# Third staging place for expert weights, with the scratch layout and early loads rearranged around it

A Trainium2 kernel in raw Bass, reviewed for correctness before it was run.

## The reference

~~~python
import math
import jax, jax.numpy as jnp
from jax import lax
import numpy as np
D_MODEL = 1024
BATCH = 1
SEQ = 256
DEPTH = 1
POOL_WINDOWS = (2, 4, 8, 16)
POOL_GROUPS = len(POOL_WINDOWS)
POOL_GROUP_W = 128
POOL_W = POOL_GROUPS * POOL_GROUP_W
GDN_HEADS = 8
GDN_DK = 128
GDN_DV = 128
GDN_W = GDN_HEADS * GDN_DK
GDN_CONV = 4
GDN_CHUNK = 64
N_BRANCH = 2
IN_SPLITS = (POOL_W,
             POOL_W + 3 * GDN_W,
             POOL_W + 4 * GDN_W,
             POOL_W + 4 * GDN_W + GDN_HEADS,
             POOL_W + 4 * GDN_W + 2 * GDN_HEADS)
IN_W = POOL_W + 4 * GDN_W + 2 * GDN_HEADS + N_BRANCH * D_MODEL
N_EXPERTS = 32
TOP_K = 4
EXPERT_HIDDEN = D_MODEL
SWIGLU_LIMIT = 7.0
SWIGLU_ALPHA = 1.702
MOE_BLOCK = 128
RMS_EPS = 1e-6
ADA_INIT_SCALE = 0.5
kernel_name = "hybrid_pool_gdn_moe_adaln"
def rmsnorm(x, g):
    xf = x.astype(jnp.float32)
    y = xf * lax.rsqrt(jnp.mean(xf * xf, axis=-1, keepdims=True) + RMS_EPS)
    return (y * g.astype(jnp.float32)).astype(x.dtype)
def l2norm(x):
    xf = x.astype(jnp.float32)
    return xf * lax.rsqrt(jnp.sum(xf * xf, axis=-1, keepdims=True) + RMS_EPS)
def multiscale_pool(u, pool_w, pool_scale):
    b, s, _ = u.shape
    uf = u.astype(jnp.float32)
    cs = jnp.cumsum(uf, axis=1)
    count = jnp.arange(1, s + 1, dtype=jnp.float32)[None, :, None]
    outs = []
    for gi, w in enumerate(POOL_WINDOWS):
        sl = slice(gi * POOL_GROUP_W, (gi + 1) * POOL_GROUP_W)
        cg = cs[..., sl]
        lag = jnp.pad(cg, ((0, 0), (w, 0), (0, 0)))[:, :s]
        mean = (cg - lag) / jnp.minimum(count, float(w))
        outs.append(mean - uf[..., sl])
    pooled = jnp.stack(outs, axis=2)
    y = jnp.einsum('bsgc,gcd->bsgd', pooled, pool_w.astype(jnp.float32)).reshape(b, s, POOL_W)
    return (y * pool_scale.astype(jnp.float32)).astype(u.dtype)
def gated_delta_rule_chunked(q, k, v, g, beta):
    b, h, s, dk = q.shape
    dv = v.shape[-1]
    nc = s // GDN_CHUNK
    q = q * (dk ** -0.5)
    q, k, v = (t.reshape(b, h, nc, GDN_CHUNK, t.shape[-1]) for t in (q, k, v))
    beta = beta.reshape(b, h, nc, GDN_CHUNK)
    g = jnp.cumsum(g.reshape(b, h, nc, GDN_CHUNK), axis=-1)
    idx = jnp.arange(GDN_CHUNK)
    causal = idx[:, None] >= idx[None, :]
    strict = idx[:, None] > idx[None, :]
    gdiff = g[..., :, None] - g[..., None, :]
    decay = jnp.where(causal, jnp.exp(jnp.where(causal, gdiff, 0.0)), 0.0)
    k_beta = k * beta[..., None]
    kk = jnp.einsum('bhnik,bhnjk->bhnij', k_beta, k) * decay
    lhs = jnp.where(strict, kk, 0.0) + jnp.eye(GDN_CHUNK, dtype=kk.dtype)
    rhs = jnp.concatenate([v * beta[..., None], k_beta * jnp.exp(g)[..., None]], axis=-1)
    sol = lax.linalg.triangular_solve(lhs, rhs, left_side=True, lower=True)
    u, w = sol[..., :dv], sol[..., dv:]
    attn_intra = jnp.einsum('bhnik,bhnjk->bhnij', q, k) * decay
    q_dec = q * jnp.exp(g)[..., None]
    g_last = g[..., -1]
    k_dec = k * jnp.exp(g_last[..., None] - g)[..., None]
    def step(state, inp):
        q_i, k_i, u_i, w_i, a_i, gl_i = inp
        v_new = u_i - jnp.einsum('bhck,bhkv->bhcv', w_i, state)
        o = jnp.einsum('bhck,bhkv->bhcv', q_i, state) + jnp.einsum('bhij,bhjv->bhiv', a_i, v_new)
        state = state * jnp.exp(gl_i)[..., None, None] + jnp.einsum('bhck,bhcv->bhkv', k_i, v_new)
        return state, o
    mv = lambda t: jnp.moveaxis(t, 2, 0)
    s0 = jnp.zeros((b, h, dk, dv), jnp.float32)
    _, o = lax.scan(step, s0, (mv(q_dec), mv(k_dec), mv(u), mv(w), mv(attn_intra), mv(g_last)))
    return jnp.moveaxis(o, 0, 2).reshape(b, h, s, dv)
def hybrid_mixer(h, w_in, conv_w, pool_w, pool_scale, a_log, dt_bias, gdn_norm_g,
                 w_pool_out, w_gdn_out, w_out):
    b, s, _ = h.shape
    proj = h @ w_in
    u_pool, qkv, z, beta_in, a_in, gate_in = jnp.split(proj, IN_SPLITS, axis=-1)
    y_pool = multiscale_pool(u_pool, pool_w, pool_scale)
    qkv = lax.conv_general_dilated(qkv, conv_w[:, None, :].astype(qkv.dtype), window_strides=(1,),
                                   padding=[(GDN_CONV - 1, 0)],
                                   dimension_numbers=('NWC', 'WIO', 'NWC'),
                                   feature_group_count=qkv.shape[-1])
    qkv = jax.nn.silu(qkv)
    q, k, v = jnp.split(qkv, 3, axis=-1)
    heads = lambda t: jnp.transpose(t.reshape(b, s, GDN_HEADS, -1), (0, 2, 1, 3))
    q = heads(l2norm(q.reshape(b, s, GDN_HEADS, GDN_DK)).reshape(b, s, GDN_W))
    k = heads(l2norm(k.reshape(b, s, GDN_HEADS, GDN_DK)).reshape(b, s, GDN_W))
    v = heads(v.astype(jnp.float32))
    beta = jnp.transpose(jax.nn.sigmoid(beta_in.astype(jnp.float32)), (0, 2, 1))
    g = -jnp.exp(a_log.astype(jnp.float32)) * jax.nn.softplus(a_in.astype(jnp.float32) + dt_bias.astype(jnp.float32))
    g = jnp.transpose(g, (0, 2, 1))
    o = gated_delta_rule_chunked(q, k, v, g, beta)
    o = jnp.transpose(o, (0, 2, 1, 3))
    o = rmsnorm(o, gdn_norm_g) * jax.nn.silu(z.astype(jnp.float32)).reshape(b, s, GDN_HEADS, GDN_DV)
    y_gdn = o.reshape(b, s, GDN_W).astype(h.dtype)
    gates = jax.nn.sigmoid(gate_in.astype(jnp.float32)).reshape(b, s, N_BRANCH, D_MODEL).astype(h.dtype)
    y = gates[:, :, 0] * (y_pool @ w_pool_out) + gates[:, :, 1] * (y_gdn @ w_gdn_out)
    return y @ w_out
def moe_ffn(h, router_w, router_b, w1, b1, w2, b2):
    b, s, d = h.shape
    t = b * s
    tk = t * TOP_K
    xt = h.reshape(t, d)
    logits = (xt @ router_w + router_b).astype(jnp.float32)
    top_val, top_idx = lax.top_k(logits, TOP_K)
    comb = jax.nn.softmax(top_val, axis=-1)
    flat_e = top_idx.reshape(tk)
    order = jnp.argsort(flat_e)
    e_sorted = flat_e[order]
    tok_sorted = (order // TOP_K).astype(jnp.int32)
    w_sorted = comb.reshape(tk)[order]
    sizes = jnp.bincount(flat_e, length=N_EXPERTS)
    padded = ((sizes + MOE_BLOCK - 1) // MOE_BLOCK) * MOE_BLOCK
    start = jnp.cumsum(sizes) - sizes
    pend = jnp.cumsum(padded)
    pstart = pend - padded
    dest = pstart[e_sorted] + (jnp.arange(tk) - start[e_sorted])
    n_blocks = -(-tk // MOE_BLOCK) + N_EXPERTS
    buf_tok = jnp.full((n_blocks * MOE_BLOCK,), t, jnp.int32).at[dest].set(tok_sorted)
    buf_w = jnp.zeros((n_blocks * MOE_BLOCK,), jnp.float32).at[dest].set(w_sorted)
    blk_e = jnp.minimum(jnp.searchsorted(pend, jnp.arange(n_blocks) * MOE_BLOCK, side='right'),
                        N_EXPERTS - 1)
    xpad = jnp.concatenate([xt, jnp.zeros((1, d), xt.dtype)], axis=0)
    def expert_block(args):
        tok_b, e = args
        xb = xpad[tok_b]
        hu = xb @ w1[e] + b1[e]
        x_glu = jnp.minimum(hu[:, 0::2], SWIGLU_LIMIT)
        x_lin = jnp.clip(hu[:, 1::2], -SWIGLU_LIMIT, SWIGLU_LIMIT)
        act = x_glu * jax.nn.sigmoid(SWIGLU_ALPHA * x_glu) * (x_lin + 1.0)
        return act @ w2[e] + b2[e]
    ys = lax.map(expert_block, (buf_tok.reshape(n_blocks, MOE_BLOCK), blk_e))
    ys = ys.reshape(n_blocks * MOE_BLOCK, d) * buf_w[:, None].astype(ys.dtype)
    out = jax.ops.segment_sum(ys, buf_tok, num_segments=t + 1)[:t]
    return out.reshape(b, s, d)
def setup_inputs(seed: int = 0) -> dict:
    key = jax.random.key(seed)
    ks = jax.random.split(key, 26)
    L, D = DEPTH, D_MODEL
    nrm = lambda k, shape: jax.random.normal(k, shape, jnp.float32)
    fan = lambda k, shape, fan_in: nrm(k, shape) * fan_in ** -0.5
    dt = jnp.exp(jax.random.uniform(ks[11], (L, GDN_HEADS), jnp.float32,
                                    minval=math.log(1e-3), maxval=math.log(1e-1)))
    return {
        "x": nrm(ks[0], (BATCH, SEQ, D)),
        "c": nrm(ks[1], (BATCH, D)),
        "ada_w": fan(ks[2], (L, D, 6 * D), D) * ADA_INIT_SCALE,
        "ada_b": 0.01 * nrm(ks[3], (L, 6 * D)),
        "norm_mix_g": 1.0 + 0.05 * nrm(ks[4], (L, D)),
        "norm_ffn_g": 1.0 + 0.05 * nrm(ks[5], (L, D)),
        "w_in": fan(ks[6], (L, D, IN_W), D),
        "conv_w": fan(ks[7], (L, GDN_CONV, 3 * GDN_W), GDN_CONV),
        "pool_w": fan(ks[8], (L, POOL_GROUPS, POOL_GROUP_W, POOL_GROUP_W), POOL_GROUP_W),
        "pool_scale": 1.0 + 0.05 * nrm(ks[9], (L, POOL_W)),
        "a_log": jnp.log(jax.random.uniform(ks[10], (L, GDN_HEADS), jnp.float32, minval=1.0, maxval=16.0)),
        "dt_bias": dt + jnp.log(-jnp.expm1(-dt)),
        "gdn_norm_g": 1.0 + 0.05 * nrm(ks[12], (L, GDN_DV)),
        "w_pool_out": fan(ks[13], (L, POOL_W, D), POOL_W),
        "w_gdn_out": fan(ks[14], (L, GDN_W, D), GDN_W),
        "w_out": fan(ks[15], (L, D, D), D),
        "router_w": fan(ks[16], (L, D, N_EXPERTS), D),
        "router_b": 0.01 * nrm(ks[17], (L, N_EXPERTS)),
        "exp_w1": fan(ks[18], (L, N_EXPERTS, D, 2 * EXPERT_HIDDEN), D),
        "exp_b1": 0.01 * nrm(ks[19], (L, N_EXPERTS, 2 * EXPERT_HIDDEN)),
        "exp_w2": fan(ks[20], (L, N_EXPERTS, EXPERT_HIDDEN, D), EXPERT_HIDDEN),
        "exp_b2": 0.01 * nrm(ks[21], (L, N_EXPERTS, D)),
        "final_norm_g": 1.0 + 0.05 * nrm(ks[22], (D,)),
    }
def reference(x, c, ada_w, ada_b, norm_mix_g, norm_ffn_g, w_in, conv_w, pool_w, pool_scale,
              a_log, dt_bias, gdn_norm_g, w_pool_out, w_gdn_out, w_out, router_w, router_b,
              exp_w1, exp_b1, exp_w2, exp_b2, final_norm_g):
    c_act = jax.nn.silu(c)
    for l in range(DEPTH):
        mod = (c_act @ ada_w[l] + ada_b[l])[:, None, :]
        sh1, sc1, gt1, sh2, sc2, gt2 = jnp.split(mod, 6, axis=-1)
        h = rmsnorm(x, norm_mix_g[l]) * (1.0 + sc1) + sh1
        x = x + gt1 * hybrid_mixer(h, w_in[l], conv_w[l], pool_w[l], pool_scale[l], a_log[l], dt_bias[l],
                                   gdn_norm_g[l], w_pool_out[l], w_gdn_out[l], w_out[l])
        h = rmsnorm(x, norm_ffn_g[l]) * (1.0 + sc2) + sh2
        x = x + gt2 * moe_ffn(h, router_w[l], router_b[l], exp_w1[l], exp_b1[l], exp_w2[l], exp_b2[l])
    return rmsnorm(x, final_norm_g)
_drawn_inputs = setup_inputs
def setup_inputs(seed=0):
    import zlib
    import numpy as np
    out = dict(_drawn_inputs(seed))
    spreads = {}
    factors = {'ada_b': 3.364,
     'norm_mix_g': 3.447,
     'pool_scale': 5.152,
     'a_log': 3.572,
     'gdn_norm_g': 7.455,
     'router_b': 49.232,
     'exp_b1': 64.0,
     'exp_b2': 64.0,
     'norm_ffn_g': 8.0}
    for name, (base, spread) in spreads.items():
        noise = np.random.default_rng([zlib.crc32(name.encode()), seed]).standard_normal(out[name].shape)
        drawn = base * np.exp(spread * noise) if base else spread * noise
        out[name] = __import__('jax').numpy.asarray(drawn.astype(out[name].dtype))
    for name, factor in factors.items():
        out[name] = (out[name] * factor).astype(out[name].dtype)
    return out
~~~

## The kernel before

This version passed the check below.

Parts that the change does not touch are left out, as marked.

~~~python
from contextlib import ExitStack
import numpy as np
import concourse.bass as bass
from concourse import mybir
F32 = mybir.dt.float32
I32 = mybir.dt.int32
U32 = mybir.dt.uint32
ALU = mybir.AluOpType
ACT = mybir.ActivationFunctionType
AX = mybir.AxisListType
P = 128
D = 1024
S = 256
T = S // P
KC = D // P
HEADS = 8
HG = 4
HALF = P // 2
POOL_BANK = (2, 0, 1, 3)
LEVELS = (8, 16, 32, 64)
OCT = 8
WINDOWS = (2, 4, 8, 16)
POOL_W = 512
GDN_W = 1024
TAPS = 4
E = 32
TOPK = 4
SLOTS = 64
MAX_BLOCKS = E + TOPK * S // SLOTS
RING = 6
PLACES = RING + 2
EARLY = 4
CW = 512
EPS = 1e-6
LIMIT = 7.0
ALPHA = 1.702
COL_POOL = 0
COL_QKV = POOL_W
COL_Z = COL_QKV + 3 * GDN_W
COL_BA = COL_Z + GDN_W
COL_GATE = COL_BA + 2 * HEADS
ROW_C = 0
ROW_ADA_B = 8
ROW_G1 = 56
ROW_G2 = 64
ROW_POOL = 72
ROW_GDN = 76
ROWS = 77
CONST = {}
# ... lines 50 to 56 left out
CONST_W = _at
# ... lines 58 to 89 left out
def program(nc, x, c, ada_w, ada_b, norm_mix_g, norm_ffn_g, w_in, conv_w, pool_w, pool_scale, a_log,
            dt_bias, gdn_norm_g, w_pool_out, w_gdn_out, w_out, router_w, router_b, exp_w1, exp_b1,
            exp_w2, exp_b2, final_norm_g, const, out):
    with ExitStack() as ctx:
        ctx.enter_context(nc.allow_non_contiguous_dma(reason="small parameter rows"))
        def sb(name, shape, dt=F32):
            return ctx.enter_context(nc.sbuf_tensor(name, shape, dt))
        def sem(name):
            return ctx.enter_context(nc.semaphore(name))
        store = sb("store", [P, PLACES * 4096 + HEADS * S])
        ring = store[:, 0:RING * 4096].rearrange("p (r c n) -> p r c n", r=RING, c=KC)
        consts = sb("consts", [P, CONST_W])
        region_x = sb("region_x", [P, 2048])
        region_h = store[:, RING * 4096:RING * 4096 + 2048]
        region_y = store[:, RING * 4096 + 2048:(RING + 1) * 4096].rearrange("p (c s) -> p c s", c=KC)
        qkv = store[:, (RING + 1) * 4096:PLACES * 4096 + HEADS * S].rearrange("p (f s) -> p f s", f=24)
        region_z = sb("region_z", [P, HEADS, S])
        work = sb("work", [P, 9728])
        cols = sb("cols", [P, ROWS])
        conv_cols = sb("conv_cols", [P, TAPS, 24])
        mod = sb("mod", [P, 48])
        scale1 = sb("scale1", [P, KC])
        scale2 = sb("scale2", [P, KC])
        c_act = sb("c_act", [P, KC])
        rw = sb("rw", [P, KC, E])
        rb = sb("rb", [P, E])
        stat = sb("stat", [P, 2, 4])
        heads_in = sb("heads_in", [P, 12, T, HEADS])
        top = sb("top", [P, T, 8])
        top_i = sb("top_i", [P, T, 8], U32)
        small = sb("small", [P, 48])
        mod_rows = sb("mod_rows", [8, 512])
        g2_rows = sb("g2_rows", [8, 512])
        mod_dram = nc.dram_tensor("mod_rows_dram", (4, D), F32).ap()
        dealt_dram = nc.dram_tensor("dealt_rows_dram", (2, D), F32).ap()
        blocks_i = sb("blocks_i", [1, 2 * P + E + 1], I32)
        def const_tile(name):
            o, w = CONST[name]
            return consts[:, o:o + w]
        ident = const_tile("ident")
        ones = const_tile("ones")
        def over_heads(tile):
# ... lines 132 to 168 left out
        o_nat = qkv[:, 16:24, :].rearrange("p (g a) s -> p g (a s)", g=2) \
            .rearrange("p g (t h n) -> p g t h n", t=T, h=HG)
        o_flat = qkv[:, 16:24, :].rearrange("p (b a) s -> p b (a s)", b=4)
        o_sq = work[:, 0:2048].rearrange("p (b n) -> p b n", b=4)
        gate1 = k_of
        xn2 = k_of.rearrange("p h s -> p (h s)").rearrange("p (t d) -> p t d", t=T)
        x1T = hT
        mixed = k_of.rearrange("p (n a) s -> p n (a s)", n=4)
        scale_row, shift_row = (q_of[:, 4 * i:4 * i + 4, :].rearrange("p a s -> p (a s)") for i in range(2))
        gt1_row = work[:, 5120:6144]
        h2 = v_of.rearrange("p h s -> p (h s)").rearrange("p (t d) -> p t d", t=T)
        m = 0
        def take(n, parts=P):
            nonlocal m
            a = work[0:parts, m:m + n]
            m += n
            return a
        b8 = region_z[:, 2:, :].rearrange("p c s -> p (c s)")
        sel = take(T * SLOTS).rearrange("p (t s) -> p t s", t=T)
# ... lines 188 to 191 left out
        xT = take(512).rearrange("p (c a s) -> p c a s", c=4, a=2)
        act_nat = take(512).rearrange("p (b n) -> p b n", b=2)
        actT = take(512).rearrange("p (b c a s) -> p b c a s", b=2, c=2, a=2)
        glu = take(512).rearrange("p (b n) -> p b n", b=2)
        lin = take(512).rearrange("p (b n) -> p b n", b=2)
        sig = take(512).rearrange("p (b n) -> p b n", b=2)
        y_nat = take(512)
        b2_rows = take(512)
        b1_rows = take(1024)
        fin_g = take(D)
        gt2_row = take(512)
        fin, fin_sq = (store[:, 2048 * i:2048 * (i + 1)].rearrange("p (t d) -> p t d", t=T) for i in range(2))
        gatew_twice = region_z[:, 0, :].rearrange("p (t n) -> p t n", t=T)
        gatewT = b8[:, 1024:1280]
        blocks_row = b8[0:E, 768:896]
        upto = b8[:, 896:928]
        ends = b8[:, 928:960]
        block_cols = b8[:, 960:964]
        counts_e = b8[0:E, 964:966]
        logits = b8[:, 0:64].rearrange("p (t e) -> p t e", t=T)
        idx = b8[:, 96:112].rearrange("p (t n) -> p t n", t=T)
# ... lines 213 to 217 left out
        bank = [ctx.enter_context(nc.psum_tensor(f"bank{i}", [P, 512], F32)) for i in range(8)]
# ... lines 219 to 369 left out
        def cut(w, lo, n=CW):
            return w[0, :, lo:lo + n].rearrange("(c p) n -> p c n", p=P)
        def slot_as(i, c):
            return ring[:, i, :, :].rearrange("p c n -> p (c n)").rearrange("p (c n) -> p c n", c=c)
        chunks = []
# ... lines 375 to 386 left out
        chunks += [("w_out", cut(w_out, CW * i)) for i in range(2)]
        parts_of = {"pool_out": 4}
        chunk_no = {}
        for n, (kind, _) in enumerate(chunks):
            chunk_no.setdefault(kind, []).append(n)
        USES = len(chunks) // RING
        assert len(chunks) % RING == 0
        w1_dram = exp_w1.rearrange("l e (p c) n -> (l e) p c n", p=P)
        w2_dram = exp_w2.rearrange("l e (b p h c) n -> (l e) b p h (c n)", b=2, h=2, p=P)
        spare = [store[:, (RING + i) * 4096:(RING + i + 1) * 4096] for i in range(2)]
        def w_slot(n, j, k):
            return ring[:, n % RING, k, j * P:(j + 1) * P]
        block = ctx.enter_context(nc.Block())
        def further_blocks(eng, body):
            eng.wait_ge(vec_route, 1)
            last = eng.value_load(blocks_i[0:1, 2 * P + E:2 * P + E + 1], min_val=E - 2, max_val=MAX_BLOCKS - 2) + 1
            with eng.Fori(1, last) as n:
                body(n)
            return last
        def at_least(eng, sem_, value):
            if not isinstance(value, int) or value > 0:
                eng.wait_ge(sem_, value)
        def expert_of(eng, n):
            return eng.value_load(blocks_i[0:1, bass.ds(n, 1)], min_val=0, max_val=E - 1)
        def first_block_of(eng, e):
            return eng.value_load(blocks_i[0:1, bass.ds(e + (2 * P - 1), 1)], min_val=1, max_val=MAX_BLOCKS - 1)
        def start_of(eng, n):
            return eng.value_load(blocks_i[0:1, bass.ds(n + P, 1)], min_val=0, max_val=S - SLOTS)
        @block.sync
        def _(sp):
# ... lines 417 to 420 left out
            for n, (kind, src) in enumerate(chunks):
                if n >= RING:
                    sp.wait_ge(used[n % RING], n // RING)
                dst = ring[:, n % RING, :, :]
                if kind in parts_of:
                    dst = slot_as(n % RING, parts_of[kind])
                if n in chunk_no["qkv"][:2]:
                    sp.dma_start(dst[:, 0:4, :], src[:, 0:4, :]).then_inc(upper_in[n - 2], 16)
                else:
                    sp.dma_start(dst, src).then_inc(landed[n % RING], 16)
                if n == RING - 1:
                    for m in chunk_no["qkv"][:2]:
                        sp.dma_start(ring[:, m, 4:8, :], chunks[m][1][:, 4:8, :]).then_inc(landed[m], 16)
                if n == RING - 1:
                    sp.dma_start(consts[:, 2 * P + 1:CONST_W], const[:, 2 * P + 1:CONST_W]).then_inc(tables_in, 16)
            def chunk_of(e, s):
                return w1_dram[e, :, 2 * s:2 * s + 2, :] if s < 4 else w2_dram[e, s - 4]
            def to_ring(e, places, blocks_before):
                for s in places:
                    sp.wait_ge(used[s], blocks_before + USES)
                    if isinstance(e, int) and e in (0, E - 1) and s in (3, 5):
                        sp.dma_start(slot_as(s, 2)[:, 0, :], chunk_of(e, s)[:, 0, :])\
                            .then_inc(hidden_in if s == 3 else last_in, 16)
                        sp.dma_start(slot_as(s, 2)[:, 1, :], chunk_of(e, s)[:, 1, :]).then_inc(landed[s], 16)
                    else:
                        sp.dma_start(slot_as(s, 2), chunk_of(e, s)).then_inc(landed[s], 16)
            def to_spare(e, i):
                sp.dma_start(spare[i].rearrange("p (c n) -> p c n", c=2), chunk_of(e, 4 + i)).then_inc(upper_in[i], 16)
            to_ring(0, range(6), 0)
            sp.wait_ge(vec_x1, 4)
            for i in range(2):
                at = slice(i * SLOTS, i * SLOTS + E)
                sp.dma_start(b1_rows[at, :], exp_b1[0][:, i * D:(i + 1) * D]).then_inc(b_in, 16)
                sp.dma_start(b2_rows[at, :], exp_b2[0][:, i * 512:(i + 1) * 512]).then_inc(b_in, 16)
            sp.dma_start(fin_g, final_norm_g.partition_broadcast(P)).then_inc(fin_in, 16)
            sp.wait_ge(pe_mo, 4)
            sp.wait_ge(pe_logits, 2)
            to_spare(1, 0)
            sp.wait_ge(pool_h2, 1)
            sp.wait_ge(vec_sel, 1)
            to_spare(1, 1)
            sp.wait_ge(vec_route, 1)
            to_ring(1, range(4), first_block_of(sp, 1))
            for e in range(2, EARLY):
                for i in range(2):
                    sp.wait_ge(landed[4 + i], 16 * (e + USES))
                    to_spare(e, i)
                to_ring(e, range(4), first_block_of(sp, e))
            with sp.Fori(EARLY, E - 1) as e:
                to_ring(e, range(6), first_block_of(sp, e))
            to_ring(E - 1, range(6), first_block_of(sp, E - 1))
            for i in range(2 * T):
                cut_ = slice((i % 2) * 512, (i % 2 + 1) * 512)
                sp.wait_ge(vec_out, i + 1)
                sp.dma_start(out[0, (i // 2) * P:(i // 2 + 1) * P, cut_], fin[:, i // 2, cut_]).then_inc(out_done, 16)
            sp.wait_ge(out_done, 16 * 2 * T)
        @block.gpsimd
        def _(pool):
            pool.wait_ge(vec_hT, 1)
            pool.dma_start(pw, pool_w[0].rearrange("g p n -> p g n")).then_inc(early_in, 16)
            for i in range(2):
                pool.dma_start(wba[:, :, 16 * i:16 * i + 16], cut(w_in, COL_BA, 2 * HEADS)).then_inc(early_in, 16)
            pool.dma_start(small[:, 0:8], dt_bias[0].partition_broadcast(P)).then_inc(early_in, 16)
            pool.dma_start(small[:, 8:16], a_log[0].partition_broadcast(P)).then_inc(early_in, 16)
            pool.dma_start(rb[:, :], router_b[0].partition_broadcast(P)).then_inc(early_in, 16)
            pool.dma_start(rw[:, :, :], router_w[0].rearrange("(c p) n -> p c n", p=P)).then_inc(early_in, 16)
            for i in range(8):
                pool.wait_ge(act_silu, i + 1)
                src = qkv[:, 2 * i:2 * i + 2, :].rearrange("p a s -> p (a s)")
                nc.gpsimd.tensor_tensor(sq[:, i, :], src, src, ALU.mult).then_inc(pool_sq, 1)
            pool.wait_ge(vec_modrows, 2)
            for src, row in ((mod_rows, shift_rows), (g2_rows, scale_rows)):
                nc.gpsimd.tensor_copy(row.rearrange("r (c p) -> r p c", c=KC),
                                      src[:, :].rearrange("r (p c) -> r p c", c=KC)).then_inc(pool_dealt, 1)
            pool.wait_ge(pool_dealt, 2)
            pool.dma_start(mod_dram.rearrange("a (b n) -> (a b) n", n=512), mod_rows[:, :]).then_inc(mod_stored, 16)
            for k, row in enumerate((shift_rows, scale_rows)):
                pool.dma_start(dealt_dram[k].rearrange("(c h p) -> h c p", c=KC, h=2),
                               row[2 + 2 * k:4 + 2 * k, :].rearrange("r (c p) -> r c p", c=KC)).then_inc(mod_stored, 16)
            pool.wait_ge(mod_stored, 16 * 3)
            pool.dma_start(gt1_row, mod_dram[0].partition_broadcast(P)).then_inc(mod_stored, 16)
            for g in range(2):
                for t in range(T):
                    pool.wait_ge(vec_l, 2 * g + t + 1)
                    nc.gpsimd.tensor_tensor(oct_diag[:, t], decay[:, t], over_heads(const_tile("octs")),
                                            ALU.mult).then_inc(pool_off, 1)
                for t in range(T):
                    pool.wait_ge(act_decay, 4 * g + 2 + t + 1)
                    nc.gpsimd.tensor_tensor(decayT[:, t], decayT[:, t], over_heads(const_tile("causal")),
                                            ALU.mult).then_inc(pool_decay, 1)
# ... lines 511 to 519 left out
            for b in range(4):
                pool.wait_ge(vec_o, b + 1)
                nc.gpsimd.tensor_tensor(o_sq[:, b, :], o_flat[:, b, :], o_flat[:, b, :], ALU.mult).then_inc(pool_osq, 1)
            pool.wait_ge(mod_rows_in, 16 * 4)
            pool.wait_ge(vec_h2, 1)
            nc.gpsimd.tensor_tensor(h2[:, 0, :], h2[:, 0, :], shift_row, ALU.add).then_inc(pool_h2, 1)
            pool.wait_ge(vec_route, 1)
            for e in range(1, EARLY):
                before = first_block_of(pool, e)
                for i in range(2):
                    pool.wait_ge(upper_in[i], 16 * (e + 1))
                    pool.wait_ge(used[4 + i], before + USES)
                    dst, src = slot_as(4 + i, 1)[:, 0, :], spare[i]
                    nc.gpsimd.tensor_tensor(dst[:, 0:16], src[:, 0:16], ones[:, 0:16], ALU.mult)
                    for lo, hi in ((16, D), (D, 2 * D), (2 * D, 3 * D), (3 * D, 4 * D)):
                        ins = nc.gpsimd.tensor_copy(dst[:, lo:hi], src[:, lo:hi])
                    ins.then_inc(landed[4 + i], 16)
        @block.scalar
        def _(act):
            act.dma_start(rows[ROW_ADA_B:ROW_ADA_B + 48, :],
                          ada_b.rearrange("l (r n) -> (l r) n", n=P)).then_inc(rows_in, 16)
            for j in range(TAPS):
                act.dma_start(conv_rows[24 * j:24 * j + 24, :],
                              conv_w[0, j, :].rearrange("(r n) -> r n", n=P)).then_inc(rows_in, 16)
            for row, src, n in ((ROW_G1, norm_mix_g, 8), (ROW_G2, norm_ffn_g, 8), (ROW_POOL, pool_scale, 4),
                                (ROW_GDN, gdn_norm_g, 1)):
                act.dma_start(rows[row:row + n, :], src.rearrange("l (r n) -> (l r) n", n=P)).then_inc(rows_in, 16)
            act.dma_start(mod_rows[:, :], ada_b[0, 2 * D:6 * D].rearrange("(r n) -> r n", n=512)).then_inc(rows_in, 16)
            for b in range(4):
                act.dma_start(g2_rows[2 * b:2 * b + 2, :],
                              norm_ffn_g[0].rearrange("(r n) -> r n", n=512)).then_inc(rows_in, 16)
            act.wait_ge(pe_c, 1)
            nc.scalar.activation(c_act[:, :], bank[7][:, 0:8], ACT.Silu).then_inc(act_c, 1)
            act.wait_ge(x_in, 16 * T)
            for t in range(T):
                nc.scalar.activation(region_y[:, 4 * t:4 * t + 4, :].rearrange("p c s -> p (c s)"), xt[:, t, :],
                                     ACT.Square, accum_out=stat[:, 0, t:t + 1]).then_inc(act_xsq, 1)
# ... lines 557 to 560 left out
            for i, n in enumerate(chunk_no["ada"]):
                act.wait_ge(used[n], 1)
                at_least(act, pe_adacol, i // 2)
                nc.scalar.activation(ada_row[i % 2], bank[5][:, :], ACT.Copy).then_inc(act_adarow, 1)
# ... lines 565 to 594 left out
            for g in range(2):
# ... lines 596 to 641 left out
                ins.then_inc(act_qs, 1)
                act.wait_ge(mod_stored, 16 * 3)
                if g:
                    act.dma_start(shift_row, dealt_dram[0].partition_broadcast(P)).then_inc(mod_rows_in, 16)
                else:
                    act.dma_start(scale_row, dealt_dram[1].partition_broadcast(P)).then_inc(mod_rows_in, 16)
            gate1_copy(1)
            for b in range(4):
                act.wait_ge(vec_ossq, b + 1)
                a = small[:, 32 + HG * b:32 + HG * (b + 1)]
                nc.scalar.activation(a, a, ACT.Sqrt, scale=1.0 / P, bias=small[:, 16:17]).then_inc(act_orms, 1)
            gate1_copy(2)
            gate1_copy(3)
            act.wait_ge(pe_o, 6)
            for t in range(T):
                act.dma_start(xt[:, t, :], x[0, t * P:(t + 1) * P, :]).then_inc(x_in, 16)
            for h in range(2):
                act.dma_start(gt2_row[h * SLOTS:(h + 1) * SLOTS, :],
                              mod_dram[3, h * 512:(h + 1) * 512].partition_broadcast(SLOTS)).then_inc(mod_rows_in, 16)
            def square(n):
                act.wait_ge(vec_x1, n + 1)
                nc.scalar.activation(mixed[:, n, :], xt[:, n // 2, (n % 2) * 512:(n % 2 + 1) * 512], ACT.Square,
                                     accum_out=stat[:, 1, n:n + 1]).then_inc(act_x1sq, 1)
# ... lines 665 to 726 left out
        def _(pe):
            def arrived(n):
                pe.wait_ge(landed[n % RING], 16 * (n // RING + 1))
            done_chunk = []
            def free_slot(n):
                done_chunk.append(n)
            def carry(mm):
                if done_chunk:
                    mm.then_inc(used[done_chunk.pop() % RING], 1)
            def project(out_ap, n, j, rhs, kc=KC, w=None):
                for k in range(kc):
# ... lines 738 to 742 left out
            def ada_rows(i):
# ... lines 744 to 746 left out
                for k in range(KC):
                    j = k % 4
                    mm = nc.tensor.matmul(bank[5][32 * j:32 * j + 32, :], c_act[:, k:k + 1].to_broadcast([P, 32]),
                                          ring[:, n, k, :], start=(k < 4), stop=(k >= 4))
                mm.then_inc(used[n], 1)
            def ada_turned(i):
                pe.wait_ge(act_adarow, i + 1)
# ... lines 754 to 775 left out
            turn_x_half(0)
            pe.wait_ge(rows_in, 16 * 14)
            nc.tensor.transpose(bank[0][:, 0:ROWS], rows[0:ROWS, :], ident[0:ROWS, 0:ROWS])
            nc.tensor.transpose(bank[0][:, 128:128 + 96], conv_rows[0:96, :], ident[0:96, 0:96]).then_inc(pe_rows, 1)
# ... lines 780 to 784 left out
            def ada_sum_row(n):
# ... lines 786 to 788 left out
                for half in range(2):
                    at = slice(half * 256, (half + 1) * 256)
                    mm = nc.tensor.matmul(bank[7][0:32, at], pick[:, 31 - n:63 - n], ada_sum[:, n % 2, 0, at],
                                          start=(n + half == 0), stop=(n == 7), skip_group_check=True)
                    mm.then_inc(pe_mod if half else used[slot], 1)
            released = {}
            for i in range(12):
# ... lines 796 to 807 left out
            def first_pairs(i, lo):
# ... lines 809 to 816 left out
                if lo:
                    mm.then_inc(pe_pair, 1)
            pe.wait_ge(upper_in[0], 16)
            first_pairs(0, 0)
            turn_x_half(1)
            first_pairs(1, 0)
            ada_rows(2)
            pe.wait_ge(upper_in[1], 16)
            first_pairs(2, 0)
            ada_turned(2)
# ... lines 827 to 829 left out
            for i in range(12):
# ... lines 831 to 838 left out
                if i == 5:
                    pe.wait_ge(tables_in, 16)
                if i % 2 and i > 3:
                    ada_sum_row(i // 2 - 2)
# ... lines 843 to 903 left out
            pool_out_tile(0, 1)
            pe.wait_ge(vec_modrows, 1)
            pe.wait_ge(vec_rnorm, 1)
            for r in range(4):
# ... lines 908 to 921 left out
            def z_tile(i, a, lo=0, hi=KC):
                n = chunk_no["z"][i // 2]
                j = 2 * (i % 2) + a
                if a == 0 and lo == 0:
                    arrived(n)
                    pe.wait_ge(*((act_z, i) if i else (vec_modrows, 1)))
                for k in range(lo, hi):
                    mm = nc.tensor.matmul(pair(7)[:, a, :], w_slot(n, j, k), hT[:, k, :],
# ... lines 930 to 948 left out
            for g in range(2):
                hs = [HG * g + h for h in range(HG)]
                lo, hi = slice(0, HALF), slice(HALF, P)
                for t in range(T):
                    b = 2 * g + t
                    tok = slice(t * P, (t + 1) * P)
                    if g:
                        pe.wait_ge(vec_o, 2 * g - 1 + t)
                        pe.wait_ge(vec_state, g)
                    else:
# ... lines 959 to 974 left out
                    if t == 0 and g == 0:
                        pe.wait_ge(vec_modrows, 2)
                        for j in range(4):
                            f = slice(j * P, (j + 1) * P)
# ... lines 979 to 982 left out
                    if t == 0:
                        grow(0)
                        if g:
                            pe.wait_ge(vec_o, 2 * g)
                        else:
                            pe.wait_ge(vec_pair, 6)
# ... lines 989 to 1070 left out
                for h in range(HG):
                    mm = nc.tensor.matmul(quad(2)[:, h], kdec[:, 0, h], vb[:, 0, h], start=True, stop=True)
                mm.then_inc(pe_o, 1)
                for h in range(HG):
                    mm = nc.tensor.matmul(quad(1)[:, h], decayT[:, 0, h], vb[:, 0, h], start=True, stop=True)
                mm.then_inc(pe_o, 1)
                if g:
                    gate1_pair(0)
# ... lines 1079 to 1091 left out
                for h in range(HG):
                    mm = nc.tensor.matmul(quad(4)[:, h], decayT[:, 1, h], vb[:, 1, h], start=True, stop=True)
                mm.then_inc(pe_o, 1)
                if g:
                    gate1_pair(2)
            def tail_pair(i, n, b, rhs):
# ... lines 1098 to 1100 left out
                if i % 2:
                    free_slot(n)
            pe.wait_ge(vec_o, 4)
            pe.wait_ge(vec_state, 2)
            pe.wait_ge(vec_on, 4)
# ... lines 1106 to 1127 left out
            def turn_x1(n):
                t, h = n // 2, n % 2
                pe.wait_ge(vec_x1, n + 1)
                for j in range(4):
                    f = 4 * h + j
# ... lines 1133 to 1212 left out
            def w1_chunk(n, q, e=0, last=False):
                if q < 3:
                    pe.wait_ge(landed[q], 16 * (e + USES + 1))
                    for i in range(2):
                        for b in range(2):
                            mm = hidden(n, q, i, b)
                    mm.then_inc(used[q], 1)
                    return
                pe.wait_ge(hidden_in, halves_in(e))
                if last:
                    for b in range(2):
                        hidden(n, q, 0, b)
                    pe.wait_ge(landed[q], 16 * (e + USES + 1))
                    hidden(n, q, 1, 0).then_inc(pe_hu, 1)
                    hidden(n, q, 1, 1).then_inc(used[q], 1)
                else:
                    pe.wait_ge(landed[q], 16 * (e + USES + 1))
                    for i in range(2):
                        mm = hidden(n, q, i, 0)
                    mm.then_inc(pe_hu, 1)
                    for i in range(2):
                        mm = hidden(n, q, i, 1)
                    mm.then_inc(used[q], 1)
            def w2_chunk(n, b, e, last=False):
                pe.wait_ge(act_actT, 2 * n + b + 1)
                if b:
                    pe.wait_ge(last_in, halves_in(e))
                if not last or not b:
                    pe.wait_ge(landed[4 + b], 16 * (e + USES + 1))
                for h in range(2):
                    if last and b and h:
                        pe.wait_ge(landed[5], 16 * (e + USES + 1))
                    for c in range(2):
                        for o in range(2):
                            lo = c * D + o * 512
                            mm = nc.tensor.matmul(bank[2][o * SLOTS:(o + 1) * SLOTS, :], actT[:, b, c, h, :],
                                                  slot_as(4 + b, 2)[:, h, lo:lo + 512],
                                                  start=(b + h + c == 0), stop=(b + h + c == 3))
                mm.then_inc(used[4 + b], 1)
            def combine(n, last=False):
                pe.wait_ge(vec_y, n + 1)
# ... lines 1254 to 1306 left out
                w2_chunk(n, 1, e, last=True)
            keep_warm(2, 0)
            pe.wait_ge(pool_h2, 1)
            gather(0)
            pe.wait_ge(vec_blocks, 1)
            nc.tensor.matmul(bank[6][:, 32:32 + E], blocks_row, const_tile("causal")[0:E, 0:E],
                             start=True, stop=True).then_inc(pe_route, 1)
            turn_x(0)
            keep_warm(2, 0)
            pe.wait_ge(b_in, 16 * 4)
            bias(0)
            w1_chunk(0, 0)
            pe.wait_ge(vec_blocks, 2)
            for i in range(2):
                mm = nc.tensor.transpose(bank[6][0:1, 64 + i * P:64 + (i + 1) * P], block_cols[:, i:i + 1], ident)
            mm.then_inc(pe_route, 1)
            w1_chunk(0, 1)
            pe.wait_ge(vec_gatew, 1)
            for t in range(T):
# ... lines 1326 to 1336 left out
        def _(dve):
# ... lines 1338 to 1354 left out
            def ada_sums(n, place):
                dve.wait_ge(landed[place % RING], 16 * (place // RING + 1))
                if n > 1:
                    dve.wait_ge(pe_mod, n - 1)
# ... lines 1359 to 1408 left out
            dve.wait_ge(vec_ba, 1)
            stt(heads_in[:, MAG], heads_in[:, APLUS], -1.0, heads_in[:, APLUS], ALU.mult, ALU.max).then_inc(vec_ba, 1)
            for i in range(2):
                dve.wait_ge(pe_pair, 12 + i + 1)
# ... lines 1413 to 1420 left out
            counts = const_tile("count").rearrange("p (g n) -> p g n", g=4)
            dve.wait_ge(tables_in, 16)
            ts(small[:, 17:18], const_tile("qscale"), EPS, None, ALU.mult)
            for i, w in enumerate(WINDOWS):
# ... lines 1425 to 1441 left out
            dve.wait_ge(pe_g, 1)
            copy(heads_in[:, GC:KDF + 1], bank[6][:, 0:64].rearrange("p (i t h) -> p i t h", i=4, t=T)).then_inc(vec_g, 1)
            dve.wait_ge(pe_ypool, 1)
            for i in range(4):
                ins = ts(y_pool[:, i, :], pair(4 + i // 2)[:, i % 2, :], cols[:, ROW_POOL + i:ROW_POOL + i + 1], None,
                         ALU.mult)
            ins.then_inc(vec_ypool, 1)
            dve.wait_ge(pe_mod, 8)
            dve.wait_ge(rows_in, 16 * 14)
            tt(mod_rows[:, :], bank[7][0:8, :], mod_rows[:, :], ALU.add).then_inc(vec_modrows, 1)
            dve.wait_ge(act_norm, 1)
            recip(norms, norms).then_inc(vec_rnorm, 1)
            dve.wait_ge(vec_modrows, 1)
            stt(g2_rows[:, :], mod_rows[:, :], 1.0, g2_rows[:, :], ALU.add, ALU.mult).then_inc(vec_modrows, 1)
            def gate_pool(i):
                dve.wait_ge(pe_pair, 18 + i + 1)
                a = region_y[:, 2 * i:2 * i + 2, :]
                dve.wait_ge(act_pair, i + 1)
                tt(a, a, pair(POOL_BANK[i]), ALU.mult).then_inc(vec_pair, 1)
            for r in range(4):
                dve.wait_ge(pe_norm, r + 1)
                for j in range(4):
                    a = qkv[:, 4 * r + j, :]
# ... lines 1465 to 1468 left out
            def squares(b):
                dve.wait_ge(pool_osq, b + 1)
                nc.vector.tensor_reduce(small[:, 32 + HG * b:32 + HG * (b + 1)],
                                        o_sq[:, b, :].rearrange("p (h n) -> p h n", h=HG),
                                        AX.X, ALU.add).then_inc(vec_ossq, 1)
            def norm_output(b):
                dve.wait_ge(act_orms, b + 1)
# ... lines 1476 to 1481 left out
            for g in range(2):
# ... lines 1483 to 1566 left out
                copy(kbg[:, 1], quad(4)).then_inc(vec_w, 1)
                dve.wait_ge(pe_o, 3 * g + 1)
                copy(state, quad(2)).then_inc(vec_state, 1)
                dve.wait_ge(pe_o, 3 * g + 2)
                copy(o_nat[:, g, 0], quad(1)).then_inc(vec_o, 1)
                dve.wait_ge(act_u, 2 * g + 2)
                dve.wait_ge(pe_ws, g + 1)
# ... lines 1574 to 1577 left out
                dve.wait_ge(act_qs, g + 1)
                dve.wait_ge(pe_o, 3 * g + 3)
                tt(o_nat[:, g, 1], o_nat[:, g, 1], quad(4), ALU.add).then_inc(vec_o, 1)
            for b in range(3):
                norm_output(b)
# ... lines 1583 to 1586 left out
            for i in range(4):
                a = region_z[:, 2 * i:2 * i + 2, :]
                stt(a, pair(i), cols[:, ROW_GDN:ROW_GDN + 1], a, ALU.mult, ALU.mult).then_inc(vec_yg, 1)
            for i in range(4):
                dve.wait_ge(pe_tail, i + 1)
                dve.wait_ge(act_gate1, i + 1)
                a, y = gate1[:, 2 * i:2 * i + 2, :], region_y[:, 2 * i:2 * i + 2, :]
                link(tt(a, a, pair(i), ALU.mult))
                tt(y, y, a, ALU.add).then_inc(vec_tail, 1)
            nc.vector.memset(gatew_twice, 0.0).then_inc(vec_gatew0, 1)
            dve.wait_ge(x_in, 16 * 2 * T)
            dve.wait_ge(mod_stored, 16 * 4)
            def add_mixed(n):
                dve.wait_ge(pe_mo, n + 1)
                a = xt[:, n // 2, (n % 2) * 512:(n % 2 + 1) * 512]
                link(tt(mixed[:, n, :], bank[4 + n][:, :], gt1_row[:, (n % 2) * 512:(n % 2 + 1) * 512], ALU.mult))
                tt(a, a, mixed[:, n, :], ALU.add).then_inc(vec_x1, 1)
            def half_of_sum(t):
                dve.wait_ge(act_x1sq, 2 * t + 1)
                ts(small[:, 18 + t:19 + t], stat[:, 1, 2 * t:2 * t + 1], 1.0 / D, EPS, ALU.mult, ALU.add)\
                    .then_inc(vec_x1part, 1)
# ... lines 1608 to 1679 left out
            dve.wait_ge(vec_gatew0, 1)
            copy(gatew_twice[:, :, 0:E], gatew)
            copy(gatew_twice[:, :, SLOTS:SLOTS + E], gatew).then_inc(vec_gatew, 1)
            dve.wait_ge(pe_route, 4)
            link(ts(small[0:1, 24:25], bank[6][0:1, 32 + E - 1:32 + E], -2.0, None, ALU.add))
            copy(blocks_i[:, 2 * P + E:2 * P + E + 1], small[0:1, 24:25])
            copy(blocks_i[:, 2 * P:2 * P + E], bank[6][0:1, 32:32 + E])
            copy(blocks_i[:, 0:2 * P], bank[6][0:1, 64:64 + 2 * P]).then_inc(vec_route, 1)
            dve.wait_ge(mod_rows_in, 16 * 4)
            dve.wait_ge(b_in, 16 * 4)
            for h in range(2):
                at = slice(h * SLOTS, h * SLOTS + E)
                ins = tt(b2_rows[at, :], b2_rows[at, :], gt2_row[at, :], ALU.mult)
            ins.then_inc(vec_b2, 1)
            dve.wait_ge(pe_route, 5)
            copy(gatewT, bank[2][:, 0:S]).then_inc(vec_b2, 1)
            def gated(n, b):
                at_least(dve, vec_act, 2 * n + b - 1)
                src = bank[b][:, :].rearrange("p (i a) -> p a i", a=2)
                ts(glu[:, b, :], src[:, 0, :], LIMIT, None, ALU.min).then_inc(vec_glu, 1)
                ts(lin[:, b, :], src[:, 1, :], LIMIT, -LIMIT, ALU.min, ALU.max).then_inc(vec_lin, 1)
                dve.wait_ge(vec_lin, 4 * n + 2 * b + 1)
                stt(lin[:, b, :], lin[:, b, :], 1.0, glu[:, b, :], ALU.add, ALU.mult).then_inc(vec_lin, 1)
                dve.wait_ge(vec_lin, 4 * n + 2 * b + 2)
                dve.wait_ge(act_sig, 2 * n + b + 1)
# ... lines 1705 to 1707 left out
            def serve(n, last=False):
# ... lines 1709 to 1720 left out
                gated(n, 0)
                dve.wait_ge(used[3], n + USES + 1)
                gated(n, 1)
                if not last:
                    dve.wait_ge(pe_gather, n + 2)
                    mark(e_next)
                dve.wait_ge(used[5], n + USES + 1)
                tt(y_nat, bank[2][:, :], gt2_row, ALU.mult).then_inc(vec_y, 1)
            dve.wait_ge(vec_route, 1)
# ... lines 1730 to 1751 left out
            half_of_squares(1)
            dve.wait_ge(fin_in, 16)
            scale_out(0)
            scale_out(1)
_INS = ["x", "c", "ada_w", "ada_b", "norm_mix_g", "norm_ffn_g", "w_in", "conv_w", "pool_w", "pool_scale", "a_log",
        "dt_bias", "gdn_norm_g", "w_pool_out", "w_gdn_out", "w_out", "router_w", "router_b", "exp_w1", "exp_b1",
        "exp_w2", "exp_b2", "final_norm_g"]
_OUT = (1, S, D)
def kernel(**inputs):
# ... lines 1761 to 1766 left out
    for name in _INS:
        a = _np.ascontiguousarray(inputs[name])
        arrays[f"in_{name}_dram"] = a
        args.append(nc.dram_tensor(f"in_{name}_dram", a.shape, _mybir.dt.from_np(a.dtype), kind="ExternalInput").ap())
    arrays["in_const_dram"] = constants()
    args.append(nc.dram_tensor("in_const_dram", (P, CONST_W), _mybir.dt.float32, kind="ExternalInput").ap())
    args.append(nc.dram_tensor("out_0_dram", _OUT, _mybir.dt.float32, kind="ExternalOutput").ap())
# ... lines 1774 to 1777 left out
~~~

## The change

The change prefetches more expert weights off the critical path. The last w1 chunk (ring slot 3) of the early experts now also goes into a spare buffer, which GpSimd copies into the ring, and the early phase grows from experts 1–3 to 1–6. Room for the new 4096-column spare comes from enlarging `work`, folding `mod_rows` and `g2_rows` into its tail, and letting `fin_g` share the spare once staging is over. `gt1_row` moves to the head of `work` and is loaded by the sync queue, with the bias rows, as soon as the delta-rule phase has released the scratch.

~~~diff
--- before.py
+++ after.py
@@ -28,9 +28,9 @@
 SLOTS = 64
 MAX_BLOCKS = E + TOPK * S // SLOTS
 RING = 6
 PLACES = RING + 2
-EARLY = 4
+EARLY = 7
 CW = 512
 EPS = 1e-6
 LIMIT = 7.0
 ALPHA = 1.702
@@ -103,9 +103,9 @@
         region_h = store[:, RING * 4096:RING * 4096 + 2048]
         region_y = store[:, RING * 4096 + 2048:(RING + 1) * 4096].rearrange("p (c s) -> p c s", c=KC)
         qkv = store[:, (RING + 1) * 4096:PLACES * 4096 + HEADS * S].rearrange("p (f s) -> p f s", f=24)
         region_z = sb("region_z", [P, HEADS, S])
-        work = sb("work", [P, 9728])
+        work = sb("work", [P, 10944])
         cols = sb("cols", [P, ROWS])
         conv_cols = sb("conv_cols", [P, TAPS, 24])
         mod = sb("mod", [P, 48])
         scale1 = sb("scale1", [P, KC])
@@ -117,10 +117,10 @@
         heads_in = sb("heads_in", [P, 12, T, HEADS])
         top = sb("top", [P, T, 8])
         top_i = sb("top_i", [P, T, 8], U32)
         small = sb("small", [P, 48])
-        mod_rows = sb("mod_rows", [8, 512])
-        g2_rows = sb("g2_rows", [8, 512])
+        mod_rows = work[0:8, 9728:10240]
+        g2_rows = work[0:8, 10240:10752]
         mod_dram = nc.dram_tensor("mod_rows_dram", (4, D), F32).ap()
         dealt_dram = nc.dram_tensor("dealt_rows_dram", (2, D), F32).ap()
         blocks_i = sb("blocks_i", [1, 2 * P + E + 1], I32)
         def const_tile(name):
@@ -174,9 +174,9 @@
         xn2 = k_of.rearrange("p h s -> p (h s)").rearrange("p (t d) -> p t d", t=T)
         x1T = hT
         mixed = k_of.rearrange("p (n a) s -> p n (a s)", n=4)
         scale_row, shift_row = (q_of[:, 4 * i:4 * i + 4, :].rearrange("p a s -> p (a s)") for i in range(2))
-        gt1_row = work[:, 5120:6144]
+        gt1_row = work[:, 0:1024]
         h2 = v_of.rearrange("p h s -> p (h s)").rearrange("p (t d) -> p t d", t=T)
         m = 0
         def take(n, parts=P):
             nonlocal m
@@ -197,10 +197,11 @@
         sig = take(512).rearrange("p (b n) -> p b n", b=2)
         y_nat = take(512)
         b2_rows = take(512)
         b1_rows = take(1024)
-        fin_g = take(D)
         gt2_row = take(512)
+        fin_g = work[:, m:m + D]
+        spare = [store[:, (RING + i) * 4096:(RING + i + 1) * 4096] for i in range(2)] + [take(4096)]
         fin, fin_sq = (store[:, 2048 * i:2048 * (i + 1)].rearrange("p (t d) -> p t d", t=T) for i in range(2))
         gatew_twice = region_z[:, 0, :].rearrange("p (t n) -> p t n", t=T)
         gatewT = b8[:, 1024:1280]
         blocks_row = b8[0:E, 768:896]
@@ -392,11 +393,12 @@
         USES = len(chunks) // RING
         assert len(chunks) % RING == 0
         w1_dram = exp_w1.rearrange("l e (p c) n -> (l e) p c n", p=P)
         w2_dram = exp_w2.rearrange("l e (b p h c) n -> (l e) b p h (c n)", b=2, h=2, p=P)
-        spare = [store[:, (RING + i) * 4096:(RING + i + 1) * 4096] for i in range(2)]
         def w_slot(n, j, k):
             return ring[:, n % RING, k, j * P:(j + 1) * P]
+        SPARE_OF = (4, 5, 3)
+        spare_in = (upper_in[0], upper_in[1], tables_in)
         block = ctx.enter_context(nc.Block())
         def further_blocks(eng, body):
             eng.wait_ge(vec_route, 1)
             last = eng.value_load(blocks_i[0:1, 2 * P + E:2 * P + E + 1], min_val=E - 2, max_val=MAX_BLOCKS - 2) + 1
@@ -444,29 +446,37 @@
                         sp.dma_start(slot_as(s, 2)[:, 1, :], chunk_of(e, s)[:, 1, :]).then_inc(landed[s], 16)
                     else:
                         sp.dma_start(slot_as(s, 2), chunk_of(e, s)).then_inc(landed[s], 16)
             def to_spare(e, i):
-                sp.dma_start(spare[i].rearrange("p (c n) -> p c n", c=2), chunk_of(e, 4 + i)).then_inc(upper_in[i], 16)
-            to_ring(0, range(6), 0)
-            sp.wait_ge(vec_x1, 4)
+                sp.dma_start(spare[i].rearrange("p (c n) -> p c n", c=2), chunk_of(e, SPARE_OF[i])) \
+                    .then_inc(spare_in[i], 16)
+            to_ring(0, range(1), 0)
+            sp.wait_ge(pe_o, 6)
+            sp.wait_ge(vec_ossq, 4)
+            sp.wait_ge(vec_o, 4)
+            sp.wait_ge(mod_stored, 16 * 3)
+            sp.dma_start(gt1_row, mod_dram[0].partition_broadcast(P)).then_inc(b_in, 16)
             for i in range(2):
                 at = slice(i * SLOTS, i * SLOTS + E)
                 sp.dma_start(b1_rows[at, :], exp_b1[0][:, i * D:(i + 1) * D]).then_inc(b_in, 16)
                 sp.dma_start(b2_rows[at, :], exp_b2[0][:, i * 512:(i + 1) * 512]).then_inc(b_in, 16)
-            sp.dma_start(fin_g, final_norm_g.partition_broadcast(P)).then_inc(fin_in, 16)
+            to_spare(1, 2)
+            to_ring(0, range(1, 6), 0)
             sp.wait_ge(pe_mo, 4)
             sp.wait_ge(pe_logits, 2)
             to_spare(1, 0)
             sp.wait_ge(pool_h2, 1)
             sp.wait_ge(vec_sel, 1)
             to_spare(1, 1)
             sp.wait_ge(vec_route, 1)
-            to_ring(1, range(4), first_block_of(sp, 1))
+            to_ring(1, range(3), first_block_of(sp, 1))
             for e in range(2, EARLY):
-                for i in range(2):
-                    sp.wait_ge(landed[4 + i], 16 * (e + USES))
+                for i in (2, 0, 1):
+                    sp.wait_ge(landed[SPARE_OF[i]], 16 * (e + USES))
                     to_spare(e, i)
-                to_ring(e, range(4), first_block_of(sp, e))
+                to_ring(e, range(3), first_block_of(sp, e))
+            sp.wait_ge(landed[3], 16 * (EARLY + USES))
+            sp.dma_start(fin_g, final_norm_g.partition_broadcast(P)).then_inc(fin_in, 16)
             with sp.Fori(EARLY, E - 1) as e:
                 to_ring(e, range(6), first_block_of(sp, e))
             to_ring(E - 1, range(6), first_block_of(sp, E - 1))
             for i in range(2 * T):
@@ -492,14 +502,13 @@
             for src, row in ((mod_rows, shift_rows), (g2_rows, scale_rows)):
                 nc.gpsimd.tensor_copy(row.rearrange("r (c p) -> r p c", c=KC),
                                       src[:, :].rearrange("r (p c) -> r p c", c=KC)).then_inc(pool_dealt, 1)
             pool.wait_ge(pool_dealt, 2)
-            pool.dma_start(mod_dram.rearrange("a (b n) -> (a b) n", n=512), mod_rows[:, :]).then_inc(mod_stored, 16)
+            pool.dma_start(mod_dram.rearrange("a (b n) -> (a b) n", n=512), mod_rows).then_inc(mod_stored, 16)
             for k, row in enumerate((shift_rows, scale_rows)):
                 pool.dma_start(dealt_dram[k].rearrange("(c h p) -> h c p", c=KC, h=2),
                                row[2 + 2 * k:4 + 2 * k, :].rearrange("r (c p) -> r c p", c=KC)).then_inc(mod_stored, 16)
             pool.wait_ge(mod_stored, 16 * 3)
-            pool.dma_start(gt1_row, mod_dram[0].partition_broadcast(P)).then_inc(mod_stored, 16)
             for g in range(2):
                 for t in range(T):
                     pool.wait_ge(vec_l, 2 * g + t + 1)
                     nc.gpsimd.tensor_tensor(oct_diag[:, t], decay[:, t], over_heads(const_tile("octs")),
@@ -525,16 +534,17 @@
             nc.gpsimd.tensor_tensor(h2[:, 0, :], h2[:, 0, :], shift_row, ALU.add).then_inc(pool_h2, 1)
             pool.wait_ge(vec_route, 1)
             for e in range(1, EARLY):
                 before = first_block_of(pool, e)
-                for i in range(2):
-                    pool.wait_ge(upper_in[i], 16 * (e + 1))
-                    pool.wait_ge(used[4 + i], before + USES)
-                    dst, src = slot_as(4 + i, 1)[:, 0, :], spare[i]
+                for i in (2, 0, 1):
+                    s = SPARE_OF[i]
+                    pool.wait_ge(spare_in[i], 16 * (e + 1))
+                    pool.wait_ge(used[s], before + USES)
+                    dst, src = slot_as(s, 1)[:, 0, :], spare[i]
                     nc.gpsimd.tensor_tensor(dst[:, 0:16], src[:, 0:16], ones[:, 0:16], ALU.mult)
                     for lo, hi in ((16, D), (D, 2 * D), (2 * D, 3 * D), (3 * D, 4 * D)):
                         ins = nc.gpsimd.tensor_copy(dst[:, lo:hi], src[:, lo:hi])
-                    ins.then_inc(landed[4 + i], 16)
+                    ins.then_inc(landed[s], 16)
         @block.scalar
         def _(act):
             act.dma_start(rows[ROW_ADA_B:ROW_ADA_B + 48, :],
                           ada_b.rearrange("l (r n) -> (l r) n", n=P)).then_inc(rows_in, 16)
@@ -543,9 +553,9 @@
                               conv_w[0, j, :].rearrange("(r n) -> r n", n=P)).then_inc(rows_in, 16)
             for row, src, n in ((ROW_G1, norm_mix_g, 8), (ROW_G2, norm_ffn_g, 8), (ROW_POOL, pool_scale, 4),
                                 (ROW_GDN, gdn_norm_g, 1)):
                 act.dma_start(rows[row:row + n, :], src.rearrange("l (r n) -> (l r) n", n=P)).then_inc(rows_in, 16)
-            act.dma_start(mod_rows[:, :], ada_b[0, 2 * D:6 * D].rearrange("(r n) -> r n", n=512)).then_inc(rows_in, 16)
+            act.dma_start(mod_rows, ada_b[0, 2 * D:6 * D].rearrange("(r n) -> r n", n=512)).then_inc(rows_in, 16)
             for b in range(4):
                 act.dma_start(g2_rows[2 * b:2 * b + 2, :],
                               norm_ffn_g[0].rearrange("(r n) -> r n", n=512)).then_inc(rows_in, 16)
             act.wait_ge(pe_c, 1)
@@ -1312,9 +1322,9 @@
             nc.tensor.matmul(bank[6][:, 32:32 + E], blocks_row, const_tile("causal")[0:E, 0:E],
                              start=True, stop=True).then_inc(pe_route, 1)
             turn_x(0)
             keep_warm(2, 0)
-            pe.wait_ge(b_in, 16 * 4)
+            pe.wait_ge(b_in, 16 * 5)
             bias(0)
             w1_chunk(0, 0)
             pe.wait_ge(vec_blocks, 2)
             for i in range(2):
@@ -1447,13 +1457,13 @@
                          ALU.mult)
             ins.then_inc(vec_ypool, 1)
             dve.wait_ge(pe_mod, 8)
             dve.wait_ge(rows_in, 16 * 14)
-            tt(mod_rows[:, :], bank[7][0:8, :], mod_rows[:, :], ALU.add).then_inc(vec_modrows, 1)
+            tt(mod_rows, bank[7][0:8, :], mod_rows, ALU.add).then_inc(vec_modrows, 1)
             dve.wait_ge(act_norm, 1)
             recip(norms, norms).then_inc(vec_rnorm, 1)
             dve.wait_ge(vec_modrows, 1)
-            stt(g2_rows[:, :], mod_rows[:, :], 1.0, g2_rows[:, :], ALU.add, ALU.mult).then_inc(vec_modrows, 1)
+            stt(g2_rows, mod_rows, 1.0, g2_rows, ALU.add, ALU.mult).then_inc(vec_modrows, 1)
             def gate_pool(i):
                 dve.wait_ge(pe_pair, 18 + i + 1)
                 a = region_y[:, 2 * i:2 * i + 2, :]
                 dve.wait_ge(act_pair, i + 1)
@@ -1594,9 +1604,9 @@
                 link(tt(a, a, pair(i), ALU.mult))
                 tt(y, y, a, ALU.add).then_inc(vec_tail, 1)
             nc.vector.memset(gatew_twice, 0.0).then_inc(vec_gatew0, 1)
             dve.wait_ge(x_in, 16 * 2 * T)
-            dve.wait_ge(mod_stored, 16 * 4)
+            dve.wait_ge(b_in, 16 * 5)
             def add_mixed(n):
                 dve.wait_ge(pe_mo, n + 1)
                 a = xt[:, n // 2, (n % 2) * 512:(n % 2 + 1) * 512]
                 link(tt(mixed[:, n, :], bank[4 + n][:, :], gt1_row[:, (n % 2) * 512:(n % 2 + 1) * 512], ALU.mult))
@@ -1685,9 +1695,9 @@
             copy(blocks_i[:, 2 * P + E:2 * P + E + 1], small[0:1, 24:25])
             copy(blocks_i[:, 2 * P:2 * P + E], bank[6][0:1, 32:32 + E])
             copy(blocks_i[:, 0:2 * P], bank[6][0:1, 64:64 + 2 * P]).then_inc(vec_route, 1)
             dve.wait_ge(mod_rows_in, 16 * 4)
-            dve.wait_ge(b_in, 16 * 4)
+            dve.wait_ge(b_in, 16 * 5)
             for h in range(2):
                 at = slice(h * SLOTS, h * SLOTS + E)
                 ins = tt(b2_rows[at, :], b2_rows[at, :], gt2_row[at, :], ALU.mult)
             ins.then_inc(vec_b2, 1)
~~~

## The check

The check is the build for the chip, then a run in the instruction-level simulator with its race detector on. The run must end, and the outputs must be finite and agree with the reference within bounds. The ways it can end:

A. it passes
B. a data race: two accesses to the same memory (SBUF, PSUM or DRAM) that nothing orders, a PSUM bank conflict among them
C. a semaphore race: a wait that different increments can meet, or an increment or clear that is not ordered with a wait and can change what the wait sees
D. deadlock or hang: instructions wait on each other for ever, whether the build finds the cycle, the simulator stops, or the run times out
E. NaN or inf turns up in an output or on the way
F. wrong values: finite, but they differ from the reference by more than the check allows
G. a read of memory that was never written or still holds another tile's data, or an access out of bounds
H. the build refuses the kernel: no space, an operand or instruction that the hardware rules do not allow, or a check of the builder such as low-precision accumulation
I. the chip stops the program with an error

## The review, before the run

**Scratch layout (`work`).** The visible `take` calls before the spare sum to 5760 columns: `sel` 128, six tiles of 512, `y_nat` 512, `b2_rows` 512, `b1_rows` 1024, `gt2_row` 512. With 4096 more, the hidden takes (lines 188–191) may use 10944 − 9856 = 1088. The new width looks like an exact fit. On that reading `gt2_row` is 6336:6848, `spare[2]` is 6848:10944, and `fin_g` covers the spare's first 1024 columns.

**SBUF space.** `work` grows by 4864 B per partition and the two row tensors give back 4096 B, so the net is +768 B. Without `consts` the total is about 203.8 kB against roughly 213.0 kB usable. That leaves about 2290 columns for `consts`, whose width is hidden; this is plausible.

**`mod_rows`/`g2_rows` under `spare[2]`.** Columns 9728 and up did not exist before, so no early tile overlaps them. Among the readers are GpSimd's copies (`pool_dealt` 2, waited before the stores) and the `mod_dram` store. Sync waits `mod_stored, 16 * 3` before `to_spare(1, 2)`. PE readers are covered by `pe_o` 6.

**Delta-rule scratch under the spare, bias rows and `gt1_row`.** Sync waits `pe_o` 6 (3 per group × 2), `vec_o` 4 and `vec_ossq` 4.
- ACT's work is behind `act_qs`, which DVE waits on before the last `vec_o`.
- GpSimd's `o_sq` writes are behind `pool_osq`, which `squares` waits on.
- `gt1_row` over `o_sq` (0:2048) is therefore safe.
- ACT loads the moved `gt2_row` after `vec_ossq` 4 and `pe_o` 6.

**`gt1_row` against `sel` and its neighbours.** DVE reads it only in `add_mixed`. Selection and gather tiles follow routing, which needs x1. The hidden takes in 128:1024 are the unseen part; an early writer there would race.

**Dropped `vec_x1` 4 wait.** The bias rows no longer alias `gt1_row`. The wait also stood before `to_spare(1, 0)`, but `pe_logits` 2 follows the `turn_x1` waits, and `pe_mo` 4 covers `region_y`.

**Bias-row partitions.** Only 0:32 and 64:96 are loaded. The old `gt1_row` happened to fill many columns of the others; a reader of full 64-row halves could now meet other stale data. The visible accesses use `at`, which has 32 rows.

**`b_in`.** Five DMAs give 80, and all three shown waits became `16 * 5`. DVE's lost `mod_stored` wait is implied through sync. Nothing that these five loads wait for depends on `add_mixed`, so there is no cycle.

**`tables_in` reused.** The table load gives 16, and expert e brings it to 16(e+1), matching GpSimd's wait. The first spare load is issued after PE and DVE have passed their visible waits for 16. The next load into a spare waits until GpSimd's copy has raised `landed`, so increments cannot be confused.

**`landed[3]`.** Ring chunks give 16·USES and expert 0 gives +16 (its other half goes to `hidden_in`). Experts 1–6 each get +16 from GpSimd. Before reload e sync waits 16(e+USES), which is expert e−1 copied. After the loop, 16(7+USES) is expert 6 copied, so `fin_g` may overwrite the spare. PE's 16(e+USES+1) still matches.

**Ring overwrite.** GpSimd waits `used[s], before + USES`, which means all blocks of earlier experts are done. The `Fori` from 7 loads all six slots behind the same count. Sync and GpSimd both use the order (2, 0, 1), and copying expert e−1 needs only experts before e−1. No deadlock found.

**Shapes and numerics.** `w1_dram[e, :, 6:8, :]` is [128, 2, 2048] and matches the spare and `slot_as(3, 1)`. The arithmetic is unchanged.

**Registers.** Six instead of three unrolled `value_load`s on sync and GpSimd, with their wait expressions, add register instructions; this looks modest.

The least trusted place is the early reuse of `work` by the sync loads, because the hidden tiles decide whether its three phase waits cover everyone.

Chances: A 79%, B 8%, C 2%, D 2%, E 2%, F 1%, G 1%, H 5%, I 0%.

Forecast: A

## The result

The version passed the check. It also gave the right result on a Trainium2 chip.

## Which parts matter

Each of these was run through the same check:

- the change without its part at lines 448 to 468 (from `sp.dma_start(spare[i].rearrange("p (c n) -> p c n", c=2), chunk_of(e, `) of the kernel before: deadlocked ("DeadlockException: Deadlock detected! / simulate(): machine quiescent with 46 timeline(s) still parked — deadlock: /   core 0 I-123: parked on SemWait { wait: SyncWait { sync_type: semaphore, id: 123, ant_name: Some("used4"), wait_mode: sem_ge_imm, wait_value: Some(5), wait_reg: None }, receive_overhead_ns: 0 }")
- the change without its part at lines 496 to 532 (from `pool.dma_start(mod_dram.rearrange("a (b n) -> (a b) n", n=512), mod_ro`) of the kernel before: was refused by the build ("IndexError: list index out of range /   line 1784, in kernel: program(nc, *args) /   line 487, in program: @block.gpsimd")
- the change without its part at lines 536 to 1316 (from `ins.then_inc(landed[4 + i], 16)`) of the kernel before: was refused by the build ("IndexError: list index out of range /   line 1784, in kernel: program(nc, *args) /   line 487, in program: @block.gpsimd")

## Why

**The `gt1_row` load and `b_in`.** DVE now stops at `dve.wait_ge(b_in, 16 * 5)` before `add_mixed`. Sync issues five loads on that semaphore: `gt1_row`, plus two rounds of `b1_rows` and `b2_rows`. They give 80, exactly the count waited for, so the wait covers all five.

In code order, sync passes `to_ring(0, range(1), 0)`, then `pe_o` 6, `vec_ossq` 4, `vec_o` 4 and `mod_stored` 48, then issues the loads. All the phase waits are met by work placed before `add_mixed`.

The first run with a part left out deadlocks; it reverts both sync's order and its number of loads, so it does not tell the two apart. With the old sync code, `to_ring(0, range(6), 0)` and `vec_x1` 4 come first, followed by only four loads on `b_in`, 64 in all. On DVE the wait for 80 stands before `add_mixed`, which raises `vec_x1`. DVE therefore cannot pass.

The report shows a wait on `used4` for 5. This fits sync's place-4 wait in `to_ring(0, …)`, with `USES` equal to 5. The last two chunks are `w_out`, so they take places 4 and 5. Their release may be carried by a later PE matmul held behind x1; those lines are left out, so that link is inferred. It suggests why places 4 and 5 are not filled before the `gt1_row` load. Keeping all six places in front of the new load, with nothing else altered, was not run.

**The third place's indices.** `SPARE_OF = (4, 5, 3)` must be used by both engines. Leaving the old `ins.then_inc(landed[4 + i], 16)` beside `for i in (2, 0, 1)` asks for `landed[6]`, while the semaphores are indexed modulo `RING` = 6; that build stopped with "IndexError: list index out of range". Reverting the GpSimd loop head stopped with the same message, probably because `landed[s]` then took some other `s`. Both runs show that the parts belong together. Neither reached execution.

**Counts on `landed[3]`.** Taking `USES` as 5, the ring chunks give 80 and expert 0 gives 16, since its other half goes to `hidden_in`. Experts 1 to 6 give 96, for a total of 192. `sp.wait_ge(landed[3], 16 * (EARLY + USES))` asks for 16·12 = 192, which is the copy of expert 6. Only then does `fin_g` overwrite the spare. At its old place, just after the bias rows, `fin_g` would be issued before the spare's loads into the same columns, so staged weights would overwrite it (not run).

**Reload of a spare.** For expert e, sync waits for `landed[SPARE_OF[i]]` at `16 * (e + USES)`, which is reached when expert e−1 has been copied. GpSimd writes the ring place only after `pool.wait_ge(used[s], before + USES)`.

**Reused `tables_in`.** The table load gives 16 and expert e brings it to 16(e+1), the value GpSimd waits for. Sync issues the first spare load after `pe_o` 6 and `vec_o` 4, past PE's and DVE's visible waits for 16.

**The spare over `mod_rows` and `g2_rows`.** The spare seems to be columns 6848 to 10944 of `work`, so it covers both. `mod_stored` 48 means the store out of `mod_rows` has ended, and that store follows the copies counted by `pool_dealt`. The printed code also implies this order without sync's own wait: ACT waits for `mod_stored` 48 in group 0, before its second `act_qs`, which DVE awaits before the fourth `vec_o`.

**Not settled.** No run removes any one phase wait, so which of them are needed is open. The hidden `take` calls and the scratch tiles of the delta rule are left out above. The full pass says that no race was found there, but not by which line.

## On a chip

The version also gave the right result on a Trainium2 chip; that result does not settle other timings and inputs. GpSimd signals only the last of its five instructions per spare; the Trainium skill's GPSIMD Engine Reference says an instruction completes only when all eight cores have done their part, and its TensorE page calls the engine's queue strict FIFO per core, which supports this. No run isolates it.

## The review in hindsight

The forecast of A was right. The deciding steps were the count for `b_in` ("Five DMAs give 80") with "Nothing that these five loads wait for depends on `add_mixed`", and the totals for `landed[3]`. The deadlocked run fits the first, without separating order from count: with the old sync code the loads stand behind `vec_x1` 4, which `add_mixed` raises, and they number four.

One step was thinner than it looks. The review listed sync's waits as `pe_o`, `vec_o` and `vec_ossq`, with `mod_stored` elsewhere, but left out the `used[0]` wait inside `to_ring(0, range(1), 0)`, which also stands before the five loads. The claim that nothing depends on `add_mixed` needed that wait as well. The run parked on `used4` suggests that a ring-release wait in this position deserved a line, together with the reason why the call for place 0 was split from the call for places 1 to 5.

Least trust went to the early reuse of `work`, a fair choice since its readers are partly left out; the pass shows no race there.

## What to carry to other kernels

When a load moves to another engine's queue, list every wait that now stands before it on that queue, those inside helper calls included, and check that none needs work which itself waits for the load. Recount the semaphore on both sides: the run with the old sync code had four loads against a wait for five, placed behind a wait that only the stalled engine could meet. When a staging table gains an entry, change every index derived from the old range together; a remaining `4 + i` ran out of range at build.
